# A change to a kernel

A Trainium2 kernel in raw Bass. Each change is traced through the code before it is run; then its result is given, and at the end why.

## The inputs

From the reference program:

~~~python
D_MODEL = 1024
BATCH = 1
SEQ = 256
DEPTH = 2
DEC_BATCH = 8
DEC_SEQ = 8
PAST_LEN = 2048
PAGE_SIZE = 128
A_HEADS = 8
A_HEAD_DIM = 64
A_WIDTH = A_HEADS * A_HEAD_DIM
DECAY_LORA = 64
AAA_LORA = 64
GATE_LORA = 128
A_PROJ = 3 * A_WIDTH + DECAY_LORA + AAA_LORA + GATE_LORA
B_BLOCKS = 8
B_WIDTH = 512
B_BLOCK = B_WIDTH // B_BLOCKS
CONV_W = 4
LRU_C = 8.0
C_HEADS = 4
C_KDIM = 128
C_VDIM = 128
C_KWIDTH = C_HEADS * C_KDIM
C_WIDTH = C_HEADS * C_VDIM
CHUNK = 64
N_IN = A_PROJ + 2 * B_WIDTH + 2 * C_KWIDTH + 2 * C_WIDTH + 3 * D_MODEL
D_FF = 2816
RMS_EPS = 1e-6
GN_EPS = 64e-5
kernel_name = 'hybrid_rwkv7_rglru_hgrn2_decode_step'
~~~

The reference program's inputs, by name, type and shape:

~~~text
x_prompt: float32 [1, 256, 1024]
x_sample: float32 [8, 8, 1024]
state_rwkv: float32 [2, 8, 8, 64, 64]
state_shift: float32 [2, 8, 1792]
state_lru: float32 [2, 8, 512]
state_conv: float32 [2, 8, 3, 512]
state_hgrn: float32 [2, 8, 4, 128, 128]
ffn1_pre_g: float32 [2, 1024]
ffn1_post_g: float32 [2, 1024]
ffn1_wg: float32 [2, 1024, 2816]
ffn1_wu: float32 [2, 1024, 2816]
ffn1_wd: float32 [2, 2816, 1024]
mix_pre_g: float32 [2, 1024]
mix_post_g: float32 [2, 1024]
w_in: float32 [2, 1024, 7936]
rwkv_mu: float32 [2, 1792]
rwkv_w0: float32 [2, 512]
rwkv_w2: float32 [2, 64, 512]
rwkv_a0: float32 [2, 512]
rwkv_a2: float32 [2, 64, 512]
rwkv_g2: float32 [2, 128, 512]
rwkv_k_k: float32 [2, 512]
rwkv_k_a: float32 [2, 512]
rwkv_r_k: float32 [2, 8, 64]
rwkv_ln_g: float32 [2, 512]
rwkv_ln_b: float32 [2, 512]
lru_conv_w: float32 [2, 4, 512]
lru_conv_b: float32 [2, 512]
lru_wa: float32 [2, 8, 64, 64]
lru_ba: float32 [2, 512]
lru_wx: float32 [2, 8, 64, 64]
lru_bx: float32 [2, 512]
lru_lam: float32 [2, 512]
hgrn_lb_logits: float32 [2, 512]
hgrn_norm_g: float32 [2, 512]
proj_a: float32 [2, 512, 1024]
proj_b: float32 [2, 512, 1024]
proj_c: float32 [2, 512, 1024]
w_out: float32 [2, 1024, 1024]
ffn2_pre_g: float32 [2, 1024]
ffn2_post_g: float32 [2, 1024]
ffn2_wg: float32 [2, 1024, 2816]
ffn2_wu: float32 [2, 1024, 2816]
ffn2_wd: float32 [2, 2816, 1024]
~~~

## The kernel

This version passes the check below. Parts that the changes do not touch are left out, as marked.

~~~python
from contextlib import ExitStack
import numpy as np
import concourse.bass as bass
from concourse import mybir
F32 = mybir.dt.float32
F32R = mybir.dt.float32r
U32 = mybir.dt.uint32
ALU = mybir.AluOpType
ACT = mybir.ActivationFunctionType
AX = mybir.AxisListType
P = 128
D = 1024
KD = D // P
L = 2
TP = 256
NB = 8
TS = 8
T = TP + NB * TS
DFF = 2816
KF = DFF // P
CH = 64
NCH = T // CH
HP = 4
BLK = 2048
EPS = 1e-6
GN_EPS = 64e-5
EM05 = float(np.exp(-0.5))
B_F1, B_A, B_B, B_C, B_G0, B_G1, B_PROJ, B_OUT, B_F2, NBLK = 0, 34, 42, 46, 54, 58, 66, 72, 76, 110
NFF = 2 * (B_A - B_F1)
Q_F1, Q_A, Q_B, Q_C, Q_G0, Q_G1, Q_PROJ, Q_OUT, Q_F2, NPAIR = 0, 26, 34, 38, 46, 50, 58, 70, 74, 100
PARAMS = [("ffn1_pre_g", 8), ("ffn1_post_g", 8), ("mix_pre_g", 8), ("mix_post_g", 8), ("ffn2_pre_g", 8),
# ... lines 32 to 34 left out
PCOL = {}
# ... lines 36 to 39 left out
NPARAM = _n
# ... lines 41 to 66 left out
CONST_AT = constants()[1]
NCONST = sum(w for _, w in CONST_AT.values())
def trunk(nc, xT, wstream, smallw, params, logits, consts, st_shift, st_rwkv, st_lru, st_conv, st_hgrn,
          yT, o_shift, o_rwkv, o_lru, o_conv, o_hgrn):
    ctx = ExitStack()
    with ctx:
        def sb(name, *shape):
            return ctx.enter_context(nc.sbuf_tensor(name, [P, *shape], F32))
        def shared(name, *shape, views=()):
            with ExitStack() as before:
                split = [before.enter_context(nc.sbuf_tensor(n, [P, *s], F32R)) for n, s in views]
            return sb(name, *shape), *split
        def sem(name):
            return ctx.enter_context(nc.semaphore(name))
        cst = sb("cst", NCONST)
        def const(name, *shape):
            a, w = CONST_AT[name]
            v = cst[:, a:a + w]
            return v.rearrange("p (a b) -> p a b", a=shape[0]) if shape else v
# ... lines 86 to 102 left out
        E = sb("E", 5, NCH, P)
        YE = sb("YE", NCH, P)
# ... lines 105 to 126 left out
        spc = sb("spc", 6, 4)
        ov, hfh, hfl, *whi = shared("ov", 64, T, views=[("hfh", (KF, T)), ("hfl", (KF, T)), ("whi0", (BLK,)), ("whi1", (BLK,))])
        gs, h32 = ov[:, 60:62, :], ov[:, 62:64, :]
        gate, pbc, oa, lo = ov[:, 0:24, :], ov[:, 24:48, :], ov[:, 48:52, :], ov[:, 52:64, :]
# ... lines 131 to 137 left out
        def chunks(v):
            return v.rearrange("p (c s) -> p c s", c=NCH)
# ... lines 140 to 145 left out
        def streams(v):
            return v.rearrange("p (b v) -> p b v", b=NB)
# ... lines 148 to 159 left out
        XPW = 3 + TP + NB * (3 + TS)
        xp = pair[:, :, :].rearrange("p a t -> p (a t)")[:, 0:4 * XPW].rearrange("p (k n) -> p k n", k=4)
        xc, lr, li, la = sq[:, 0:4, :], sq[:, 4:8, :], ho[:, 0:4, :], ho[:, 4:8, :]
        lth, lb_, lge = lo[:, 0:4, :], lo[:, 4:8, :], lo[:, 8:12, :]
        merged = pbc[:, 12:20, :]
        dps = ctx.enter_context(nc.psum_tensor("dps", [P, 4, 512], F32))
        mx = ctx.enter_context(nc.psum_tensor("mx", [P, 4, 512], F32))
# ... lines 167 to 181 left out
        S = {n: sem(n) for n in names}
        w_loaded = [sem("w_loaded0"), sem("w_loaded1")]
        pair_free = [sem("pair_free0"), sem("pair_free1")]
        def pcol(name, i, n=1):
            a = PCOL[name]
            return prm[:, a + i:a + i + n] if isinstance(i, int) else prm[:, bass.ds(i + a, n)]
        def tiles_at(t, i, n):
            return t[:, i:i + n, :] if isinstance(i, int) else t[:, bass.ds(i, n), :]
        def tile_at(t, i):
            return t[:, i, :] if isinstance(i, int) else t[:, bass.ds(i, 1), :].rearrange("p a t -> p (a t)")
        def wait_block(eng, l, j):
            eng.wait_ge(S["block_done"], l * NBLK + (j + 3))
        def wait_apart(eng, name, value):
            value = eng.to_reg(value)
            eng.wait_ge(S["const_loaded"], 16)
            eng.wait_ge(S[name], value)
# ... lines 198 to 202 left out
            def load(l, i, b, s):
                sp.dma_start(raw[s][:, :], wstream[bass.ds(l * NBLK + i * 2 + (b + s), 1), :, :]
                             .rearrange("a p n -> (a p) n")).then_inc(w_loaded[s], 16)
# ... lines 206 to 222 left out
        def _(pool):
# ... lines 224 to 227 left out
            def lay(t, l):
                return t[bass.ds(l, 1)]
            with pool.Fori(0, L) as l:
# ... lines 231 to 263 left out
                with pool.Fori(0, 4) as p:
                    n = l * 4 + p
                    wait_apart(pool, "oc_ready", n + 1)
                    pool.dma_start(hs[:, :, :], st_hgrn[bass.ds(n, 1)].rearrange("a p b v -> (a p) b v"))\
                        .then_inc(S["hs_loaded"], 16)
# ... lines 269 to 280 left out
        def _(pe):
            pe.sem_inc(S["block_done"], 2)
            pe.wait_ge(S["const_loaded"], 16)
            def block_in(l, half, s):
                pe.wait_ge(w_loaded[s], (l * (NBLK // 2) + half) * 16 + 16)
            def pair_wait(l, qhalf, s):
                pe.wait_ge(pair_free[s], l * (NPAIR // 2) + qhalf + 1)
            def tiles(s, kt, width, src, half, cols=(0, 1), col0=0, fresh=None):
                w = raw[s][:, 0:kt * width].rearrange("p (k n) -> p k n", k=kt)
                for c in cols:
                    for k in range(kt):
                        if fresh and c == 0 and k % 2 == 0:
                            u_wait(*fresh, k)
                        m = pe.matmul(dps[:, 2 * half + c, 0:T], w[:, k, (col0 + c) * P:(col0 + c + 1) * P],
                                      src[:, k, :], start=k == 0, stop=k == kt - 1, skip_group_check=True)
                return m
            def norm_sum(l, idx, turns=range(4)):
                for j in turns:
                    pe.wait_ge(S["sq_ready"], l * 24 + (4 * idx + j + 1))
                    for k in (2 * j, 2 * j + 1):
                        m = pe.matmul(mx[:, 3, 0:T], ones, sq[:, k, :], start=k == 0, stop=k == KD - 1,
                                      skip_group_check=True)
                    if j == 3:
                        m.then_inc(S["sum_done"], 1)
            def u_wait(l, n, k):
                pe.wait_ge(S["u_ready"], l * 12 + (4 * n + k // 2 + 1))
            def dense(l, b, q, turns, n_in=None):
                with pe.Fori(0, turns) as i:
                    for s in range(2):
                        block_in(l, i + b // 2, s)
                        pair_wait(l, i + q // 2, s)
                        tiles(s, KD, 256, u, s, fresh=None if n_in is None or s else (l, n_in))\
                            .then_inc(S["block_done"], 1)
            def split_tiles(s, kt, hi, lo_, half, first=True, last=True, k0=0, fresh=None):
                wh, wl = (v[s][:, 0:kt * 256].rearrange("p (k n) -> p k n", k=kt) for v in (whi, wlo))
                for c in range(2):
                    for k in range(kt):
                        if fresh and c == 0 and k % 2 == 0:
                            u_wait(*fresh, k)
                        for i, (w, v) in enumerate(((wh, hi), (wh, lo_), (wl, hi))):
                            m = pe.matmul(dps[:, 2 * half + c, 0:T], w[:, k, c * P:(c + 1) * P], v[:, k0 + k, :],
                                          start=first and k == 0 and i == 0, stop=last and k == kt - 1 and i == 2,
                                          skip_group_check=True)
                return m
            def ffn(l, b, q, f):
                def split_in(i, j):
                    pe.wait_ge(S["lo_ready"], l * NFF + i * 2 + (B_A * f + j + 3))
                norm_sum(l, 4 * f)
                with pe.Fori(0, KF // 2) as i:
                    for s in range(2):
                        split_in(i, s)
                        pair_wait(l, i + q // 2, s)
                        split_tiles(s, KD, uh[:, :, :], ul[:, :, :], s, fresh=None if s else (l, 2 * f))\
                            .then_inc(S["block_done"], 1)
                for j in range(12):
                    half, part = j // 3, j % 3
                    pe.wait_ge(S["lo_ready"], l * NFF + (B_A * f + KF + j + 3))
                    if part == 0:
                        pair_wait(l, (q + KF + half) // 2, half % 2)
                    pe.wait_ge(S["h_ready"], l * 22 + (11 * f + 1 + (4, 8, 11)[part]))
                    split_tiles(j % 2, 8 if part < 2 else 6, hfh, hfl, half % 2, first=part == 0, last=part == 2,
                                k0=8 * part).then_inc(S["block_done"], 1)
                    if j in (4, 7, 10):
                        norm_sum(l, 4 * f + 1, (j // 3 - 1,))
                norm_sum(l, 4 * f + 1, (3,))
            def key_sums(l, p):
                n = l * HP + p
                pe.wait_ge(S["kksq_ready"], n + 1)
                pe.matmul(mx[:, 3, 0:T], blk, kksq, start=True, stop=True).then_inc(S["kn_done"], 1)
                pe.wait_ge(S["rkr_ready"], n + 1)
                pe.matmul(mx[:, 1, 0:T], blk, rkr, start=True, stop=True).then_inc(S["rk_done"], 1)
            def attention(l, p, chunks_):
                n = l * HP + p
                for c in chunks_:
                    if c >= 2:
                        pe.wait_ge(S["abq_ready"], n * 5 + (c - 1))
                    pe.matmul(mx[:, c % 2, 0:256], E[:, 2, c, :], E[:, 0:2, c, :], start=True, stop=True,
                              skip_group_check=True)
                    pe.matmul(mx[:, c % 2, 256:512], E[:, 3, c, :], E[:, 0:2, c, :], start=False, stop=True,
                              skip_group_check=True).then_inc(S["abq_done"], 1)
            def rwkv_pair(l, p, more):
                n = l * HP + p
                def filler(f):
                    s, c = f // 2, f % 2
                    if c == 0:
                        block_in(l, p + B_C // 2, s)
                        pair_wait(l, p + Q_C // 2, s)
                    m = tiles(s, KD, 256, u, s, cols=(c,))
                    if c == 1:
                        m.then_inc(S["block_done"], 1)
# ... lines 371 to 465 left out
                    attention(l, p + 1, (4,))
            def hgrn_head(l, p):
                n = l * 4 + p
                SPAN = [(0, P), (P, 2 * P), (2 * P, T)]
                def filler(f):
                    s, c = f // 2, f % 2
                    if c == 0:
                        block_in(l, p + B_G1 // 2, s)
                        pair_wait(l, p + Q_G1 // 2, s)
                    m = tiles(s, KD, 256, u, s, cols=(c,))
                    if c == 1:
                        m.then_inc(S["block_done"], 1)
                pe.wait_ge(S["hsig_ready"], n + 1)
                for c, (a, b) in enumerate(SPAN):
                    m = pe.transpose(mx[0:b - a, 2, c * P:(c + 1) * P], hv[:, a:b], ident)
                m.then_inc(S["ht_done"], 1)
                filler(0)
                pe.wait_ge(S["hq_ready"], n + 1)
                for a, b in SPAN:
                    m = pe.matmul(mx[0:b - a, 0, a:b], hk[:, a:b], hq[:, a:b], start=True, stop=True)
                m.then_inc(S["att_done"], 1)
                for li in range(7):
                    pe.wait_ge(S["qk_ready"], n * 7 + (li + 1))
                    for a, b in SPAN if li < 3 else SPAN[:2]:
                        m = pe.matmul(mx[0:b - a, (li + 1) % 2, a:b], ks[:, a:b], qp[:, a:b], start=True, stop=True)
                    m.then_inc(S["att_done"], 1)
                    if li in (0, 2, 4):
                        filler(1 + li // 2)
                pe.wait_ge(S["hkt_ready"], n + 1)
                for c, (a, b) in enumerate(SPAN):
                    m = pe.transpose(mx[0:b - a, 3, c * P:(c + 1) * P], ks[:, a:b], ident)
                m.then_inc(S["ht_done"], 1)
                pe.wait_ge(S["ht_ready"], n * 2 + 2)
                pe.matmul(mx[:, 2, 0:P], kt3[:, 0, :], vt3[:, 0, :], start=True, stop=True)
                pe.matmul(mx[:, 2, P:2 * P], kt3[:, 1, :], vt3[:, 1, :], start=True, stop=True)\
                    .then_inc(S["hst1_done"], 1)
                pe.wait_ge(S["hb_ready"], n + 1)
                for j in range(2):
                    m = pe.matmul(mx[:, j, :], kt3[0:CH, 2, :], hvb[0:CH, 4 * j:4 * j + 4, :], start=True, stop=True)
                m.then_inc(S["hst_done"], 1)
                pe.wait_ge(S["hst1_ready"], n + 1)
                pe.wait_ge(S["hs_loaded"], n * 16 + 16)
                pe.matmul(mx[:, 3, 0:P], vt3[:, 0, :], att[:, 0:P], start=True, stop=True)
                pe.matmul(mx[:, 3, P:2 * P], vt3[:, 1, :], att[:, P:2 * P], start=True, stop=False)
                pe.matmul(mx[:, 3, P:2 * P], hst[:, 0, :], qp[:, P:2 * P], start=False, stop=True)
                pe.matmul(mx[:, 3, 2 * P:T], vt3[0:CH, 2, :], att[0:CH, 2 * P:T], start=True, stop=False)
                for b in range(NB):
                    t0 = TP + b * TS
                    m = pe.matmul(mx[:, 3, t0:t0 + TS], hs[:, b, :], qp[:, t0:t0 + TS], start=False, stop=b == NB - 1)
                m.then_inc(S["o_done"], 1)
                pe.wait_ge(S["osq_ready"], n + 1)
                pe.matmul(mx[:, 2, 0:T], ones, osq, start=True, stop=True).then_inc(S["om_done"], 1)
            with pe.Fori(0, L) as l:
                ffn(l, B_F1, Q_F1, 0)
                norm_sum(l, 2)
                dense(l, B_A, Q_A, 3, n_in=1)
                for s in range(2):
                    block_in(l, B_A // 2 + 3, s)
                    pair_wait(l, Q_A // 2 + 3, s)
                    tiles(s, KD, P, u, s, cols=(0,)).then_inc(S["block_done"], 1)
                dense(l, B_B, Q_B, 1)
                pe.wait_ge(S["sw_loaded"], l * 16 + 16)
                pe.wait_ge(S["lora_act_ready"], l + 1)
                for kind in range(3):
                    if kind:
# ... lines 531 to 545 left out
                for kind in range(2):
                    if kind:
                        pe.wait_ge(S["lgate_ready"], l * 2 + 1)
                    for j in range(4):
                        m = pe.matmul(mx[:, j, 0:T], sw[:, 2 + kind, j * P:(j + 1) * P], xc[:, j, :], start=True, stop=True)
# ... lines 551 to 554 left out
                pe.wait_ge(S["ob_ready"], l + 1)
                pe.wait_ge(S["oc_ready"], l * 4 + 5)
                for br, src in enumerate((oa, ob, oc)):
                    for s in range(2):
# ... lines 559 to 573 left out
        def _(act):
            def fn(out, in_, f, **kw):
                return nc.scalar.activation(out, in_, f, **kw)
# ... lines 577 to 580 left out
            act.wait_ge(S["lgexp_in"], 1)
            fn(lgt[:, 2:4, :], lgt[:, 0:2, :], ACT.Exp).then_inc(S["lgexp_out"], 1)
            def root(l, idx):
                act.wait_ge(S["sum_done"], l * 6 + (idx + 1))
                fn(rt[:, :], mx[:, 3, 0:T], ACT.Sqrt, scale=1.0 / D, bias=epst[:, 0:1]).then_inc(S["rt_ready"], 1)
            def norm(l, idx):
                for j in range(4):
                    act.wait_ge(S["x_new"], l * 12 + (4 * (idx // 2) + j + 1))
                    fn(sq[:, 2 * j:2 * j + 2, :], x[:, 2 * j:2 * j + 2, :], ACT.Square).then_inc(S["sq_ready"], 1)
                root(l, idx)
            def read_squared(l, j, s, k):
                wait_block(act, l, j)
                src = dps[:, 2 * s:2 * s + 2, 0:T]
                fn(sq[:, k:k + 2, :], src, ACT.Square).then_inc(S["sq_ready"], 1)
                fn(ho[:, k:k + 2, :], src, ACT.Copy).then_inc(pair_free[s], 1)
            def split_hi(l, i, j, s, f):
                act.wait_ge(w_loaded[s], (l * (NBLK // 2) + i + ((0, B_F2)[f] + j) // 2) * 16 + 16)
                wait_block(act, l, i * 2 + ((0, B_F2)[f] + j - 2))
                fn(whi[s][:, :], raw[s][:, :], ACT.Copy).then_inc(S["hi_ready"], 1)
            def read_pair(l, j, s, dst, f, n=2):
                wait_block(act, l, j)
                return fn(dst, dps[:, 2 * s:2 * s + n, 0:T], f)
            def ffn(l, b, f):
                for s in range(2):
                    split_hi(l, 0, s, s, f)
                norm(l, 4 * f)
                for j in range(4):
                    act.wait_ge(S["uf_ready"], l * 8 + (4 * f + j + 1))
                    fn(uh[:, 2 * j:2 * j + 2, :], u[:, 2 * j:2 * j + 2, :], ACT.Copy)\
                        .then_inc(S["uh_ready"], 1)
                with act.Fori(0, KF // 2) as i:
                    act.wait_ge(S["h_ready"], l * 22 + i + (11 * f + 1))
                    read_pair(l, i * 2 + b, 0, gs[:, :, :], ACT.Silu).then_inc(pair_free[0], 1)
                    for s in range(2):
                        split_hi(l, i, 2 + s, s, f)
                for j in range(12):
                    if j % 3 == 2:
                        read_squared(l, b + KF + j, j // 3 % 2, j // 3 * 2)
                    if j < 10:
                        split_hi(l, 0, KF + j + 2, j % 2, f)
                root(l, 4 * f + 1)
            def key_square(n):
                act.wait_ge(S["kk0_ready"], n + 1)
                fn(kksq, kk0, ACT.Square).then_inc(S["kksq_ready"], 1)
            def key_norm(n):
                act.wait_ge(S["kn_done"], n + 1)
                fn(nrm, mx[:, 3, 0:T], ACT.Sqrt).then_inc(S["norm_ready"], 1)
            def decays(n):
                act.wait_ge(S["cumm_ready"], n + 1)
                fn(gam, cum, ACT.Exp)
                fn(igam, cum, ACT.Exp, scale=-1.0)
                fn(gamm, cumm, ACT.Exp).then_inc(S["gam_ready"], 1)
                for h in range(2):
                    r = slice(CH * h, CH * h + CH)
                    m = fn(E[r, 4, :, r], chunks(xs[r, 2, :]), ACT.Copy)
                m.then_inc(S["ve_ready"], 1)
            def rwkv_pair(l, p, more):
                n = l * HP + p
                act.wait_ge(S["tok_done"], n * 3 + 1)
                fn(btok[:, :, :], chunks(mx23[:, 0:640]), ACT.Copy).then_inc(S["tok_ready"], 1)
                act.wait_ge(S["tok_done"], n * 3 + 2)
                fn(ktok[:, :, :], chunks(mx01[:, 0:640]), ACT.Copy).then_inc(S["tok_ready"], 1)
                act.wait_ge(S["tok_done"], n * 3 + 3)
                fn(vtok[:, :, :], chunks(mx[:, 2, 0:T]), ACT.Copy).then_inc(S["tok_ready"], 1)
                for li in range(1, 6):
                    nch = NCH if li <= 2 else NCH - 1
                    act.wait_ge(S["z_done"], n * 6 + (li + 1))
                    fn(zs[:, 0:nch, :], mx01[:, 0:nch * P].rearrange("p (c s) -> p c s", c=nch), ACT.Copy)\
                        .then_inc(S["z_ready"], 1)
                    if li == 2:
                        read_pair(l, p * 2 + B_C, 0, tiles_at(pbc, p * 4 + 8, 2), ACT.Copy).then_inc(pair_free[0], 1)
                    if li == 3 and more:
                        key_square(n + 1)
                    if li == 4 and more:
                        key_norm(n + 1)
                if more:
                    decays(n + 1)
                act.wait_ge(S["yt_done"], n + 1)
                fn(y_, mx[:, 3, 0:T], ACT.Copy).then_inc(S["yt_ready"], 1)
                act.wait_ge(S["dev_ready"], n + 1)
                fn(ysq, dev, ACT.Square).then_inc(S["devsq_ready"], 1)
                act.wait_ge(S["var_done"], n + 1)
                fn(sd, mx[:, 3, 0:T], ACT.Sqrt, scale=1.0 / CH, bias=epst[:, 1:2]).then_inc(S["sd_ready"], 1)
                read_pair(l, p * 2 + (B_C + 1), 1, tiles_at(pbc, p * 4 + 10, 2), ACT.Copy).then_inc(pair_free[1], 1)
            def hgrn_head(l, p):
                n = l * 4 + p
                act.wait_ge(S["oc_ready"], n + 1)
                for dst, t in ((sgq, 8), (sgf, 12), (sgz, 20)):
                    fn(dst, tile_at(pbc, p + t), ACT.Sigmoid)
                fn(hv, tile_at(pbc, p + 16), ACT.Copy).then_inc(S["hsig_ready"], 1)
                act.wait_ge(S["ht_done"], n * 2 + 1)
                fn(vt3[:, 0:2, :], mx[:, 2, 0:2 * P].rearrange("p (c v) -> p c v", c=2), ACT.Copy)
                fn(vt3[0:CH, 2, :], mx[0:CH, 2, 2 * P:3 * P], ACT.Copy).then_inc(S["ht_ready"], 1)
                read_pair(l, p * 2 + B_G1, 0, tiles_at(gate, p * 4 + 8, 2), ACT.Sigmoid).then_inc(pair_free[0], 1)
                read_pair(l, p * 2 + (B_G1 + 1), 1, tiles_at(gate, p * 4 + 10, 2), ACT.Sigmoid)\
                    .then_inc(pair_free[1], 1)
                act.wait_ge(S["ht_done"], n * 2 + 2)
                fn(kt3[:, 0:2, :], mx[:, 3, 0:2 * P].rearrange("p (c v) -> p c v", c=2), ACT.Copy)
                fn(kt3[0:CH, 2, :], mx[0:CH, 3, 2 * P:3 * P], ACT.Copy).then_inc(S["ht_ready"], 1)
                act.wait_ge(S["o_done"], n + 1)
                fn(osb, mx[:, 3, 0:T], ACT.Copy)
                fn(osq, mx[:, 3, 0:T], ACT.Square).then_inc(S["osq_ready"], 1)
                act.wait_ge(S["om_done"], n + 1)
                fn(hrt, mx[:, 2, 0:T], ACT.Sqrt, scale=1.0 / P, bias=epst[:, 0:1]).then_inc(S["osd_ready"], 1)
            with act.Fori(0, L) as l:
                ffn(l, B_F1, 0)
                act.wait_ge(S["prm_ready"], l + 1)
                norm(l, 2)
                with act.Fori(0, 3) as i:
                    for s in range(2):
                        read_pair(l, i * 2 + (B_A + s), s, tiles_at(pa, i * 4 + 2 * s, 2), ACT.Copy)\
                            .then_inc(pair_free[s], 1)
                for s in range(2):
                    read_pair(l, B_A + 6 + s, s, pa[:, 12 + s:13 + s, :], ACT.Copy, n=1).then_inc(pair_free[s], 1)
                act.drain().then_inc(S["pa_ready"], 1)
                act.wait_ge(S["lora_in_ready"], l + 1)
                fn(bb[0:CH, :], xs[0:CH, 0, :], ACT.Tanh)
                fn(bb[CH:P, :], xs[CH:P, 0, :], ACT.Copy)
                fn(kp, xs[:, 1, :], ACT.Sigmoid).then_inc(S["lora_act_ready"], 1)
                for s in range(2):
                    read_pair(l, B_B + s, s, pbc[:, 2 * s:2 * s + 2, :], ACT.Copy).then_inc(pair_free[s], 1)
                for kind in range(3):
                    act.wait_ge(S["lora_done"], l * 3 + (kind + 1))
# ... lines 704 to 708 left out
                            m = fn(dst, src, ACT.Copy)
                    m.then_inc(S["lora_ready"], 1)
                for s in range(2):
                    read_pair(l, B_B + 2 + s, s, pbc[:, 4 + 2 * s:6 + 2 * s, :], ACT.Copy).then_inc(pair_free[s], 1)
                key_square(l * HP)
                decays(l * HP)
                key_norm(l * HP)
                with act.Fori(0, HP - 1) as p:
                    rwkv_pair(l, p, True)
                rwkv_pair(l, HP - 1, False)
                act.drain().then_inc(S["pbc_ready"], 1)
                act.wait_ge(S["oa_ready"], l * 4 + 5)
                for s in range(2):
                    read_pair(l, B_G0 + s, s, gate[:, 2 * s:2 * s + 2, :], ACT.Sigmoid).then_inc(pair_free[s], 1)
                for kind in range(2):
                    act.wait_ge(S["lg_done"], l * 2 + (kind + 1))
                    for j in range(4):
                        m = fn((lr, li)[kind][:, j, :], mx[:, j, 0:T], ACT.Sigmoid,
                               bias=pcol(("lru_ba", "lru_bx")[kind], j))
                    m.then_inc(S["lgate_ready"], 1)
                for s in range(2):
                    read_pair(l, B_G0 + 2 + s, s, gate[:, 4 + 2 * s:6 + 2 * s, :], ACT.Sigmoid)\
                        .then_inc(pair_free[s], 1)
                fn(spc[:, 0, :], pcol("lru_lam", 0, 4), ACT.Abs)
                act.drain()
                fn(spc[:, 1, :], spc[:, 0, :], ACT.Exp, scale=-1.0)
                act.drain()
                fn(spc[:, 2, :], spc[:, 1, :], ACT.Ln, bias=1.0).then_inc(S["spln_ready"], 1)
                act.wait_ge(S["lam_ready"], l + 1)
                for j in range(4):
                    fn(la[:, j, :], lr[:, j, :], ACT.Exp, scale=spc[:, 4, j:j + 1])
                for j in range(4):
                    m = fn(lth[:, j, :], lr[:, j, :], ACT.Tanh, scale=spc[:, 5, j:j + 1])
                m.then_inc(S["a_ready"], 1)
                fn(lge, pbc[:, 4:8, :], ACT.Gelu_apprx_tanh)
                act.wait_ge(S["b2_ready"], l + 1)
                fn(lth, lb_, ACT.Sqrt).then_inc(S["bs_ready"], 1)
                act.wait_ge(S["ob_ready"], l + 1)
                with act.Fori(0, 4) as p:
                    hgrn_head(l, p)
                for j in range(4):
                    read_squared(l, B_OUT + j, j % 2, 2 * j)
                root(l, 3)
                ffn(l, B_F2, 1)
        @block.vector
        def _(dve):
            def tt(out, a, b, op):
                return nc.vector.tensor_tensor(out, a, b, op)
            def mul(out, a, b):
                return nc.vector.tensor_tensor(out, a, b, ALU.mult)
            def stt(out, in0, scalar, in1, op0, op1):
                return nc.vector.scalar_tensor_tensor(out=out, in0=in0, scalar=scalar, in1=in1, op0=op0, op1=op1)
            def ts(out, in0, s1, op0, s2=None, op1=None):
                if op1 is None:
                    return nc.vector.tensor_scalar(out, in0, s1, None, op0)
                return nc.vector.tensor_scalar(out, in0, s1, s2, op0, op1)
# ... lines 765 to 769 left out
            dve.sem_inc(S["oc_ready"], 1)
# ... lines 771 to 792 left out
            fence()
            def norm_in(l, idx, gname, split=False):
                dve.wait_ge(S["rt_ready"], l * 6 + (idx + 1))
                nc.vector.reciprocal(rs[:, :], rt[:, :])
                fence()
                def low(j):
                    k = slice(2 * j, 2 * j + 2)
                    dve.wait_ge(S["uh_ready"], l * 8 + (idx + j + 1))
                    tt(ul[:, k, :], u[:, k, :], uh[:, k, :].bitcast(F32), ALU.subtract).then_inc(S["u_ready"], 1)
                for j in range(4):
                    for k in (2 * j, 2 * j + 1):
                        m = stt(u[:, k, :], x[:, k, :], pcol(gname, k), rs[:, :], ALU.mult, ALU.mult)
                    m.then_inc(S["uf_ready" if split else "u_ready"], 1)
                    if split and j:
                        low(j - 1)
                if split:
                    low(3)
            def norm_out(l, idx, gname, step):
                dve.wait_ge(S["rt_ready"], l * 6 + (idx + 1))
                nc.vector.reciprocal(rs[:, :], rt[:, :])
                fence()
                for j in range(4):
                    for k in (2 * j, 2 * j + 1):
                        stt(ho[:, k, :], ho[:, k, :], pcol(gname, k), rs[:, :], ALU.mult, ALU.mult)
                    fence()
                    k = slice(2 * j, 2 * j + 2)
                    stt(x[:, k, :], ho[:, k, :], step, x[:, k, :], ALU.mult, ALU.add).then_inc(S["x_new"], 1)
            def ffn(l, b, f):
                names = (("ffn1_pre_g", "ffn1_post_g"), ("ffn2_pre_g", "ffn2_post_g"))[f]
                q = (Q_F1, Q_F2)[f]
                def split_lo(i, j, s):
                    dve.wait_ge(S["hi_ready"], l * NFF + i * 2 + (B_A * f + j + 1))
                    tt(wlo[s][:, :], raw[s][:, :], whi[s][:, :].bitcast(F32), ALU.subtract).then_inc(S["lo_ready"], 1)
                for s in range(2):
                    split_lo(0, s, s)
                norm_in(l, 4 * f, names[0], split=True)
                with dve.Fori(0, KF // 2) as i:
                    split_lo(i, 2, 0)
                    dve.wait_ge(pair_free[0], l * (NPAIR // 2) + i + (q // 2 + 2))
                    wait_block(dve, l, i * 2 + (b + 1))
                    mul(h32, dps[:, 2:4, 0:T], gs[:, :, :]).then_inc(pair_free[1], 1)
                    fence()
                    nc.vector.tensor_copy(tiles_at(hfh, i * 2, 2), h32)
                    fence()
                    tt(tiles_at(hfl, i * 2, 2), h32, tiles_at(hfh, i * 2, 2).bitcast(F32), ALU.subtract)
                    dve.drain().then_inc(S["h_ready"], 1)
                    split_lo(i, 3, 1)
                for j in range(2, 12):
                    split_lo(0, KF + j, j % 2)
                norm_out(l, 4 * f + 1, names[1], 0.5)
            def token_shift(l, src, k0, nk, strided, parts=(0, 1)):
                mu0 = PCOL["rwkv_mu"]
                if strided is None:
                    s, sh, mu = src[:, k0:k0 + nk, :], shift_in[:, k0:k0 + nk, :], prm[:, mu0 + k0:mu0 + k0 + nk]
                else:
                    s = src[:, 0:12, :].rearrange("p (i j) t -> p i j t", i=3)[:, :, bass.ds(strided, 1), :]\
                        .rearrange("p i j t -> p i (j t)")
                    sh = shift_in[:, 0:12, :].rearrange("p (i j) t -> p i j t", i=3)[:, :, bass.ds(strided, 1), :]\
                        .rearrange("p i j t -> p i (j t)")
                    mu = prm[:, mu0:mu0 + 12].rearrange("p (i j) -> p i j", i=3)[:, :, bass.ds(strided, 1)]\
                        .rearrange("p i j -> p (i j)")
                d = dd[:, 0:nk, :]
                ds_, sd_ = (v[:, :, TP:T].rearrange("p i (b t) -> p i b t", b=NB) for v in (d, s))
                if 0 in parts:
                    tt(d[:, :, 1:TP], s[:, :, 0:TP - 1], s[:, :, 1:TP], ALU.subtract)
                    ts(d[:, :, 0:1], s[:, :, 0:1], -1.0, ALU.mult)
                    for i in range(nk):
                        tt(ds_[:, i, :, 1:TS], sd_[:, i, :, 0:TS - 1], sd_[:, i, :, 1:TS], ALU.subtract)
                        tt(ds_[:, i, :, 0], sh[:, i, :], sd_[:, i, :, 0], ALU.subtract)
                    fence()
                if 1 not in parts:
                    return None
                mul(d, d, mu.unsqueeze(2).to_broadcast([P, nk, T]))
                fence()
                return tt(xs[:, 0:nk, :], d, s, ALU.add)
            def half(kind, h, a, b):
                r = slice(CH * h, CH * h + CH)
                return mul(E[r, kind, :, r], chunks(a[r, :]), chunks(b[r, :]))
            r_, k_, v_ = (xs[:, i, :] for i in range(3))
            def prepare(l, p, step):
# ... lines 873 to 876 left out
                elif step == 1:
                    token_shift(l, pa, 0, 3, p, parts=(1,))
                    fence()
                    mul(kk0, k_, pcol("rwkv_k_k", p).to_broadcast([P, T])).then_inc(S["kk0_ready"], 1)
                elif step == 2:
                    ts(logd, tile_at(lo, p), -EM05, ALU.mult)
# ... lines 883 to 887 left out
                elif step == 3:
                    tt(cumm, cum, logd, ALU.subtract).then_inc(S["cumm_ready"], 1)
                    stt(rkr, r_, pcol("rwkv_r_k", p), kp, ALU.mult, ALU.mult).then_inc(S["rkr_ready"], 1)
                elif step == 4:
                    dve.wait_ge(S["rk_done"], n + 1)
# ... lines 893 to 903 left out
            def masks(l, p, chunks_):
                n = l * HP + p
                for c in chunks_:
                    dve.wait_ge(S["abq_done"], n * 5 + (c + 1))
                    mask = mask_p if c < NCH - 1 else mask_s
                    mul(abq[:, c, :, :].rearrange("p (a k) s -> p a (k s)", a=2),
                        mx[:, c % 2, :].rearrange("p (a m) -> p a m", a=2),
                        mask.unsqueeze(1).to_broadcast([P, 2, 2 * P])).then_inc(S["abq_ready"], 1)
            def rwkv_pair(l, p, more):
                n = l * HP + p
                nc.vector.tensor_copy(gchunk[:, :], chunks(gam)[:, 0:NCH - 1, CH - 1])
                nc.vector.tensor_copy(gstream[:, :], gam[:, TP:T].rearrange("p (b t) -> p b t", b=NB)[:, :, TS - 1])
                fence()
                def level_part(li):
                    nch = NCH if li <= 2 else NCH - 1
                    return mul(ao[li % 2][:, 0:nch, :], abq[:, 0:nch, 0, :],
                               level[:, li, :].unsqueeze(1).to_broadcast([P, nch, P]))
# ... lines 921 to 927 left out
                dve.wait_ge(S["z_done"], n * 6 + 1)
                tt(tinv, identb, chunks(mx01[:, 0:640]), ALU.subtract).then_inc(S["t_ready"], 1)
                for li in range(1, 6):
                    nch = NCH if li <= 2 else NCH - 1
# ... lines 932 to 947 left out
                for c in range(NCH - 1):
                    g = gchunk[:, c:c + 1]
                    dve.wait_ge(S["p_done"], n * 4 + (c + 1))
                    ts(pn[:, :], mx[:, 0, 0:CH], -1.0, ALU.mult).then_inc(S["pn_ready"], 1)
                    if c:
                        ts(stg[:, :], st[:, c, :], g, ALU.mult)
# ... lines 954 to 960 left out
                    else:
                        ts(st[:, 1, :], mx[:, 3, 0:CH], g, ALU.mult).then_inc(S["s_ready"], 1)
                    fence()
                    if more:
# ... lines 965 to 973 left out
                def own_stream(src):
                    mul(tmpb, streams(src), maskb)
                    fence()
                    nc.vector.tensor_reduce(ps1[:, :], tmpb.rearrange("p b v -> p v b"), AX.X, ALU.add)
                    fence()
                dve.wait_ge(S["sp_done"], n + 1)
                own_stream(mx[:, 0, :])
                stt(pn[:, :], mx[:, 1, 0:CH], -1.0, ps1[:, :], ALU.mult, ALU.subtract).then_inc(S["spn_ready"], 1)
                if more:
                    for h in range(2):
# ... lines 984 to 1005 left out
                dve.wait_ge(S["mean_done"], n + 1)
                stt(dev, mx[:, 2, 0:T], -1.0 / CH, y_, ALU.mult, ALU.add).then_inc(S["dev_ready"], 1)
                if more:
                    masks(l, p + 1, (0, 1))
# ... lines 1010 to 1024 left out
            def rglru(l):
# ... lines 1026 to 1039 left out
                        for dst, src in ((xc[:, k, 0:TP], xp[:, k, j:j + TP]), (xcs[:, k, :, :], xps[:, k, :, j:j + TS])):
                            if j == 0:
                                m = ts(dst, src, w, ALU.mult, pcol("lru_conv_b", k), ALU.add)
                            else:
                                m = stt(dst, src, w, dst, ALU.mult, ALU.add)
                    if j < 3:
                        fence()
                m.then_inc(S["xc_ready"], 1)
                dve.wait_ge(S["lru_free"], l + 1)
                nc.vector.tensor_copy(conv_out[:, :, 0, :], xp[:, :, TP:TP + 3])
                for k in range(4):
                    nc.vector.tensor_copy(conv_out[:, k, 1:NB + 1, :], xps[:, k, :, TS:TS + 3])
                ts(spc[:, 3, :], pcol("lru_lam", 0, 4), -1.0, ALU.mult, 0.0, ALU.max)
                fence()
                dve.wait_ge(S["spln_ready"], l + 1)
                tt(spc[:, 3, :], spc[:, 3, :], spc[:, 2, :], ALU.add)
                fence()
                ts(spc[:, 4, :], spc[:, 3, :], -8.0, ALU.mult)
                ts(spc[:, 5, :], spc[:, 3, :], 8.0, ALU.mult).then_inc(S["lam_ready"], 1)
                mul(li, li, xc)
                dve.wait_ge(S["a_ready"], l + 1)
                mul(lb_, la, la)
                fence()
                stt(lb_, lb_, 1.0, lth, ALU.add, ALU.mult).then_inc(S["b2_ready"], 1)
                las, lbs = (v[:, :, TP:T].rearrange("p k (b n) -> p k b n", b=NB)[:, :, :, 0] for v in (la, lb_))
                h0 = lru_out[:, :, 1:NB + 1]
                mul(h0, las, lru_in[:, :, :])
                fence()
                mul(la, la, seg_b.unsqueeze(1).to_broadcast([P, 4, T]))
                dve.wait_ge(S["bs_ready"], l + 1)
                mul(lb_, lth, li)
# ... lines 1071 to 1077 left out
                nc.vector.tensor_copy(lru_out[:, :, 1:NB + 1],
                                      lr[:, :, TP:T].rearrange("p k (b n) -> p k b n", b=NB)[:, :, :, TS - 1])\
                    .then_inc(S["lru_out_ready"], 1)
                mul(ob, lr, lge).then_inc(S["ob_ready"], 1)
                nc.vector.tensor_copy(lbc[:, 1, :], tile_at(lbt, l))
                fence()
                ts(lbc[:, 0, :], lbc[:, 1, :], -1.0, ALU.mult, 1.0, ALU.add)
                fence()
            def hgrn_head(l, p):
                n = l * 4 + p
                dve.wait_ge(S["hsig_ready"], n + 1)
# ... lines 1089 to 1094 left out
                nc.vector.tensor_copy(pre, hf)
                ts(hk, hf, -1.0, ALU.mult, 1.0, ALU.add).then_inc(S["hq_ready"], 1)
                def keep(mask, bank, small=True):
                    mask = mask.bitcast(U32)
                    nc.vector.copy_predicated(att[:, 0:TP].rearrange("p (c t) -> p c t", c=2),
                                              mask.unsqueeze(1).to_broadcast([P, 2, P]),
                                              mx[:, bank, 0:TP].rearrange("p (c t) -> p c t", c=2))
                    if small:
                        nc.vector.copy_predicated(att[0:CH, TP:T], mask[0:CH, 0:CH], mx[0:CH, bank, TP:T])
# ... lines 1104 to 1106 left out
                    def part(v, which):
                        return v[:, 0:e].rearrange("p (n w) -> p n w", w=2 * h)[:, :, which * h:which * h + h]
                    def edge(v, which):
                        last = v[:, 0:e].rearrange("p (n w) -> p n w", w=2 * h)[:, :, which * h + h - 1:which * h + h]
                        return last.to_broadcast([P, e // (2 * h), h])
# ... lines 1112 to 1138 left out
                dve.wait_ge(S["hst_done"], n + 1)
                tt(hsn[:, :, :], hsn[:, :, :], streams(mx01), ALU.add).then_inc(S["hsn_ready"], 1)
                dve.wait_ge(S["osd_ready"], n + 1)
                nc.vector.reciprocal(hrs, hrt)
                fence()
                mul(osb, osb, hrs)
                fence()
                stt(tile_at(oc, p), osb, pcol("hgrn_norm_g", p), gzs, ALU.mult, ALU.mult).then_inc(S["oc_ready"], 1)
                fence()
            with dve.Fori(0, L) as l:
                nc.vector.tensor_copy(prm[:, :], tile_at(prm_all, l)).then_inc(S["prm_ready"], 1)
                ffn(l, B_F1, 0)
                norm_in(l, 2, "mix_pre_g")
                dve.wait_ge(S["pa_ready"], l + 1)
                dve.wait_ge(S["shift_loaded"], l * 16 + 16)
                token_shift(l, pa, 12, 2, None).then_inc(S["lora_in_ready"], 1)
                dve.wait_ge(S["shift_free"], l + 1)
                nc.vector.tensor_copy(shift_out[:, :, 0:1], pa[:, :, TP - 1:TP])
                nc.vector.tensor_copy(shift_out[:, :, 1:NB + 1],
                                      pa[:, :, TP:T].rearrange("p k (b n) -> p k b n", b=NB)[:, :, :, TS - 1])\
                    .then_inc(S["shift_out_ready"], 1)
                wait_apart(dve, "lora_ready", l * 3 + 3)
                for step in range(6):
                    prepare(l, 0, step)
                dve.wait_ge(S["gam_ready"], l * HP + 1)
                for kind, a, b in ((0, kksq, gamm), (1, r_, gam), (2, bb, igam), (3, kp, igam)):
# ... lines 1165 to 1175 left out
                for br in range(3):
                    for s in range(2):
                        for half in range(2):
# ... lines 1179 to 1184 left out
                            mul(dst, dps[:, 2 * half:2 * half + 2, 0:T], gate[:, 8 * br + k:8 * br + k + 2, :])\
                                .then_inc(pair_free[half], 1)
                            if br:
                                fence()
# ... lines 1189 to 1193 left out
def tiles_first(a, n):
    a = a.reshape(a.shape[0], n, P, *a.shape[2:])
    return np.moveaxis(a, 2, 1)
def weight_blocks(w, k_parts, width, l):
    w = w[l].reshape(w.shape[1] // P, P, w.shape[2])
    out = []
    for c in range(0, w.shape[2], width):
        k = 0
        for kt in k_parts:
            part = np.moveaxis(w[k:k + kt, :, c:c + width], 0, 1).reshape(P, -1)
            blk = np.zeros((P, BLK), np.float32)
            blk[:, :part.shape[1]] = part
            out.append(blk)
            k += kt
    return out
def kernel(**inputs):
    import concourse.bacc as _bacc
    from concourse.bass_utils import run_bass_kernel_spmd as _run
    I = {k: np.asarray(v) for k, v in inputs.items()}
# ... lines 1213 to 1252 left out
    args = {k: nc.dram_tensor(f"in_{k}", v.shape, F32, kind="ExternalInput").ap() for k, v in arrays.items()}
    args.update({k: nc.dram_tensor(f"out_{k}", s, F32, kind="ExternalOutput").ap() for k, s in outs.items()})
# ... lines 1255 to 1269 left out
~~~

## The check

Each version is built for the chip and then run in the instruction-level simulator with its race detector on. The run must end, and the outputs must be finite and agree with the reference within bounds. A version can fail by a data race, a semaphore race, a deadlock, NaN or inf, wrong values, a read of memory that it has not written, or a refusal by the build. The simulator fills memory that was never written with NaN and refuses most reads of bytes that still belong to an earlier tile. The race detector takes semaphore waits and drains, with what follows from them, as order. Queue order serves between TensorE's matmuls and transposes, except in the row-tile case below; on another engine it does not order a compute instruction's write after an earlier compute instruction's read, whatever the distance. It also counts as data races, when nothing orders them, two engines on one PSUM bank and 32-partition quadrant, reads included; two matmuls from different row tiles of one tiling mode into one bank and quadrant; and two Pool instructions in which different Q7 cores both read or both write the same 16 partitions, the cores being counted from each operand's start partition. A wait on an engine's compute instruction covers its earlier compute instructions. Most reads of SBUF or PSUM bytes last written under another tensor's name are refused, padding included.

## Change 1, to the kernel above

~~~diff
--- before.py
+++ after.py
@@ -489,12 +489,11 @@
                     for a, b in SPAN if li < 3 else SPAN[:2]:
                         m = pe.matmul(mx[0:b - a, (li + 1) % 2, a:b], ks[:, a:b], qp[:, a:b], start=True, stop=True)
                     m.then_inc(S["att_done"], 1)
-                    if li in (0, 2, 4):
-                        filler(1 + li // 2)
                 pe.wait_ge(S["hkt_ready"], n + 1)
                 for c, (a, b) in enumerate(SPAN):
                     m = pe.transpose(mx[0:b - a, 3, c * P:(c + 1) * P], ks[:, a:b], ident)
                 m.then_inc(S["ht_done"], 1)
+                filler(1)
                 pe.wait_ge(S["ht_ready"], n * 2 + 2)
                 pe.matmul(mx[:, 2, 0:P], kt3[:, 0, :], vt3[:, 0, :], start=True, stop=True)
                 pe.matmul(mx[:, 2, P:2 * P], kt3[:, 1, :], vt3[:, 1, :], start=True, stop=True)\
@@ -515,6 +514,8 @@
                 m.then_inc(S["o_done"], 1)
                 pe.wait_ge(S["osq_ready"], n + 1)
                 pe.matmul(mx[:, 2, 0:T], ones, osq, start=True, stop=True).then_inc(S["om_done"], 1)
+                filler(2)
+                filler(3)
             with pe.Fori(0, L) as l:
                 ffn(l, B_F1, Q_F1, 0)
                 norm_sum(l, 2)
@@ -662,18 +663,18 @@
                 act.wait_ge(S["var_done"], n + 1)
                 fn(sd, mx[:, 3, 0:T], ACT.Sqrt, scale=1.0 / CH, bias=epst[:, 1:2]).then_inc(S["sd_ready"], 1)
                 read_pair(l, p * 2 + (B_C + 1), 1, tiles_at(pbc, p * 4 + 10, 2), ACT.Copy).then_inc(pair_free[1], 1)
-            def hgrn_head(l, p):
-                n = l * 4 + p
-                act.wait_ge(S["oc_ready"], n + 1)
+            def head_functions(l, p):
                 for dst, t in ((sgq, 8), (sgf, 12), (sgz, 20)):
                     fn(dst, tile_at(pbc, p + t), ACT.Sigmoid)
                 fn(hv, tile_at(pbc, p + 16), ACT.Copy).then_inc(S["hsig_ready"], 1)
+            def hgrn_head(l, p, more):
+                n = l * 4 + p
                 act.wait_ge(S["ht_done"], n * 2 + 1)
                 fn(vt3[:, 0:2, :], mx[:, 2, 0:2 * P].rearrange("p (c v) -> p c v", c=2), ACT.Copy)
                 fn(vt3[0:CH, 2, :], mx[0:CH, 2, 2 * P:3 * P], ACT.Copy).then_inc(S["ht_ready"], 1)
-                read_pair(l, p * 2 + B_G1, 0, tiles_at(gate, p * 4 + 8, 2), ACT.Sigmoid).then_inc(pair_free[0], 1)
-                read_pair(l, p * 2 + (B_G1 + 1), 1, tiles_at(gate, p * 4 + 10, 2), ACT.Sigmoid)\
-                    .then_inc(pair_free[1], 1)
+                if more:
+                    act.wait_ge(S["hq_ready"], n + 1)
+                    head_functions(l, p + 1)
                 act.wait_ge(S["ht_done"], n * 2 + 2)
                 fn(kt3[:, 0:2, :], mx[:, 3, 0:2 * P].rearrange("p (c v) -> p c v", c=2), ACT.Copy)
                 fn(kt3[0:CH, 2, :], mx[0:CH, 3, 2 * P:3 * P], ACT.Copy).then_inc(S["ht_ready"], 1)
@@ -682,10 +683,18 @@
                 fn(osq, mx[:, 3, 0:T], ACT.Square).then_inc(S["osq_ready"], 1)
                 act.wait_ge(S["om_done"], n + 1)
                 fn(hrt, mx[:, 2, 0:T], ACT.Sqrt, scale=1.0 / P, bias=epst[:, 0:1]).then_inc(S["osd_ready"], 1)
+                for s in range(2):
+                    read_pair(l, p * 2 + (B_G1 + s), s, tiles_at(gate, p * 4 + 8 + 2 * s, 2), ACT.Sigmoid)\
+                        .then_inc(pair_free[s], 1)
             with act.Fori(0, L) as l:
                 ffn(l, B_F1, 0)
                 act.wait_ge(S["prm_ready"], l + 1)
                 norm(l, 2)
+                fn(spc[:, 0, :], pcol("lru_lam", 0, 4), ACT.Abs)
+                act.drain()
+                fn(spc[:, 1, :], spc[:, 0, :], ACT.Exp, scale=-1.0)
+                act.drain()
+                fn(spc[:, 2, :], spc[:, 1, :], ACT.Ln, bias=1.0).then_inc(S["spln_ready"], 1)
                 with act.Fori(0, 3) as i:
                     for s in range(2):
                         read_pair(l, i * 2 + (B_A + s), s, tiles_at(pa, i * 4 + 2 * s, 2), ACT.Copy)\
@@ -718,6 +727,7 @@
                 rwkv_pair(l, HP - 1, False)
                 act.drain().then_inc(S["pbc_ready"], 1)
                 act.wait_ge(S["oa_ready"], l * 4 + 5)
+                fn(lge, pbc[:, 4:8, :], ACT.Gelu_apprx_tanh)
                 for s in range(2):
                     read_pair(l, B_G0 + s, s, gate[:, 2 * s:2 * s + 2, :], ACT.Sigmoid).then_inc(pair_free[s], 1)
                 for kind in range(2):
@@ -729,23 +739,19 @@
                 for s in range(2):
                     read_pair(l, B_G0 + 2 + s, s, gate[:, 4 + 2 * s:6 + 2 * s, :], ACT.Sigmoid)\
                         .then_inc(pair_free[s], 1)
-                fn(spc[:, 0, :], pcol("lru_lam", 0, 4), ACT.Abs)
-                act.drain()
-                fn(spc[:, 1, :], spc[:, 0, :], ACT.Exp, scale=-1.0)
-                act.drain()
-                fn(spc[:, 2, :], spc[:, 1, :], ACT.Ln, bias=1.0).then_inc(S["spln_ready"], 1)
                 act.wait_ge(S["lam_ready"], l + 1)
                 for j in range(4):
                     fn(la[:, j, :], lr[:, j, :], ACT.Exp, scale=spc[:, 4, j:j + 1])
                 for j in range(4):
                     m = fn(lth[:, j, :], lr[:, j, :], ACT.Tanh, scale=spc[:, 5, j:j + 1])
                 m.then_inc(S["a_ready"], 1)
-                fn(lge, pbc[:, 4:8, :], ACT.Gelu_apprx_tanh)
                 act.wait_ge(S["b2_ready"], l + 1)
                 fn(lth, lb_, ACT.Sqrt).then_inc(S["bs_ready"], 1)
                 act.wait_ge(S["ob_ready"], l + 1)
-                with act.Fori(0, 4) as p:
-                    hgrn_head(l, p)
+                head_functions(l, 0)
+                with act.Fori(0, 3) as p:
+                    hgrn_head(l, p, True)
+                hgrn_head(l, 3, False)
                 for j in range(4):
                     read_squared(l, B_OUT + j, j % 2, 2 * j)
                 root(l, 3)
@@ -1049,13 +1055,7 @@
                 nc.vector.tensor_copy(conv_out[:, :, 0, :], xp[:, :, TP:TP + 3])
                 for k in range(4):
                     nc.vector.tensor_copy(conv_out[:, k, 1:NB + 1, :], xps[:, k, :, TS:TS + 3])
-                ts(spc[:, 3, :], pcol("lru_lam", 0, 4), -1.0, ALU.mult, 0.0, ALU.max)
-                fence()
-                dve.wait_ge(S["spln_ready"], l + 1)
-                tt(spc[:, 3, :], spc[:, 3, :], spc[:, 2, :], ALU.add)
-                fence()
-                ts(spc[:, 4, :], spc[:, 3, :], -8.0, ALU.mult)
-                ts(spc[:, 5, :], spc[:, 3, :], 8.0, ALU.mult).then_inc(S["lam_ready"], 1)
+                dve.wait_ge(S["lgate_ready"], l * 2 + 2)
                 mul(li, li, xc)
                 dve.wait_ge(S["a_ready"], l + 1)
                 mul(lb_, la, la)
@@ -1149,6 +1149,13 @@
                 nc.vector.tensor_copy(prm[:, :], tile_at(prm_all, l)).then_inc(S["prm_ready"], 1)
                 ffn(l, B_F1, 0)
                 norm_in(l, 2, "mix_pre_g")
+                ts(spc[:, 3, :], pcol("lru_lam", 0, 4), -1.0, ALU.mult, 0.0, ALU.max)
+                fence()
+                dve.wait_ge(S["spln_ready"], l + 1)
+                tt(spc[:, 3, :], spc[:, 3, :], spc[:, 2, :], ALU.add)
+                fence()
+                ts(spc[:, 4, :], spc[:, 3, :], -8.0, ALU.mult)
+                ts(spc[:, 5, :], spc[:, 3, :], 8.0, ALU.mult).then_inc(S["lam_ready"], 1)
                 dve.wait_ge(S["pa_ready"], l + 1)
                 dve.wait_ge(S["shift_loaded"], l * 16 + 16)
                 token_shift(l, pa, 12, 2, None).then_inc(S["lora_in_ready"], 1)
~~~

### Trace

1. The hunks in order.
 - PE `hgrn_head`: the fillers after levels 0, 2, 4 go. `filler(1)` follows the `kt3` transposes; `filler(2)` and `filler(3)` follow the `om_done` matmul. Touched: dps halves, `w_loaded`, `pair_free`, `block_done`.
 - ACT `hgrn_head`: the `oc_ready` wait goes. The sigmoids and the `hv` copy become `head_functions`, issued for head p+1 inside head p after a `hq_ready` wait. They write `sgq`, `sgf`, `sgz`, `hv` and increment `hsig_ready`.
 - ACT: both gate `read_pair` calls move behind `osd_ready`.
 - ACT: the `spc` Abs/Exp/Ln chain moves up behind `norm(l, 2)`; the `lge` Gelu moves up behind the `oa_ready` wait.
 - ACT: heads are peeled: `head_functions(l, 0)`, three trips with more, one without.
 - DVE: the `spc` 3..5 arithmetic moves behind `norm_in(l, 2)`; `rglru` gains a wait on `lgate_ready`.

2. Do the moved fillers deadlock? At head p, `filler(0)` waits `pair_free[0]` at `l*50 + p + 25 + 1`, which head p-1's final s=0 read supplies. ACT's s=0 read in head p waits on the block finished by `filler(1)`, issued before `om_done`. The s=1 read waits on `filler(3)`, which follows `om_done` but waits only on `w_loaded[1]` and head p-1's `pair_free[1]`. The four fillers still issue two blocks in order 0, 1. The SP load loop is left out, yet the block counts keep their order. No cycle shows.

3. Is the late gate write seen by the merge? Formerly `osd_ready` followed the gate writes on ACT; now it precedes them. DVE's merge reads `gate[:, 8 * br + k ...]`, and the last head writes gate 20..23. The writes increment `pair_free[0]` and `pair_free[1]`. Projection matmuls reuse those dps halves, so a PE wait on `pair_free` would carry the order to DVE through `block_done`. Those PE lines are partly left out. Nothing printed contradicts this order.

4. The `spc` move. ACT has waited `prm_ready` before reading `lru_lam`; drains separate Abs, Exp and Ln; DVE waits `spln_ready` before reading row 2. In layer 1, DVE's rewriting of rows 4 and 5 follows layer 0's ACT reads through many waits, `a_ready` among them. ACT then waits `lam_ready` before the scaled Exp. The old `spln_ready` wait in `rglru` came behind the gate sigmoids and also ordered `mul(li, li, xc)`; the new wait `lgate_ready >= l*2 + 2` restores this, since its second increment follows the `li` writes.

5. The Gelu move. `lge` is `lo[:, 8:12, :]`, ov rows 60..63, also used in the decay and gate phase. ACT first waits `oa_ready >= l*4 + 5`, behind the four RWKV head pairs. Its input `pbc[:, 4:8, :]` came from ACT itself, with a drain before. DVE's `ob` product needs `bs_ready`, which follows it on ACT.

6. WAR on the early `head_functions(l, p + 1)`. `hv` is read by the PE transposes; ACT has waited `ht_done >= n*2 + 1`, whose increment is on the last of the three. `sgq` and `sgf` feed lines 1089 to 1094, left out, in front of the `hq_ready` increment. Where `gzs` is made from `sgz` is not printed. Left open, not used for the verdict.

7. WAR on the rest of ACT's head without `oc_ready`. `osb` and `hrt` of head p-1 are read by DVE before that head's `oc` write. ACT writes them in head p behind `o_done` and `om_done`, which PE reaches after `qk_ready` increments from DVE's head p, later than head p-1 on DVE. `vt3` and `kt3` readers on PE precede head p's transposes, which increment `ht_done`. Closed.

8. What else did `hsig_ready` order? It is PE's only wait at the head's start:
 `pe.wait_ge(S["hsig_ready"], n + 1)`
 `pe.transpose(mx[0:b - a, 2, c * P:(c + 1) * P], hv[:, a:b], ident)`
 The transposes write mx bank 2 on partitions 0..127. At the end of the head before, PE writes bank 2 with the `ones`/`osq` matmul and ACT reads it:
 `fn(hrt, mx[:, 2, 0:T], ACT.Sqrt, ...).then_inc(S["osd_ready"], 1)`
 Formerly head 1's `hsig_ready` increment came after this read in ACT order, behind `oc_ready` as well. So PE's transpose was behind it.

9. By hand with l=0, heads 0 and 1. ACT: `head_functions(0, 0)` makes `hsig_ready` 1. In head 0, after the `vt3` copies and `hq_ready >= 1`, `head_functions(0, 1)` makes it 2. Only later come the `kt3` copies, the `osb`/`osq` reads, and the Sqrt read of bank 2 behind `om_done >= 1`. PE: the `om_done` matmul, `filler(2)`, `filler(3)`, then head 1's `hsig_ready >= 2`, already met, then transposes into bank 2.

10. Does a filler close the gap? `filler(2)` waits `pair_free[1] >= 0 + 25 + 1 = 26`, the release from before head 0's own s=1 read, so it does not name the Sqrt. `block_in(..., 1)` waits on a weight load for that block; the load feeds these fillers and cannot need ACT's later s=1 read of their result. `filler(3)` adds no wait because c is 1. Head 1's `filler(0)` does wait for head 0's s=0 gate read, behind the Sqrt, but it stands after the transposes. The 16 filler matmuls give time, not order. The middle trip, head 1 to 2, is identical: `hsig_ready` reaches 3 before head 1's Sqrt. After head 3 there is no early function call, so the last trip lacks the gap.

11. Do the accesses count as conflicting? Same bank 2, same quadrants, overlapping columns 0..319, a TensorE write against a ScalarE read. The Trainium skill's PSUM page says the hardware does not arbitrate such a pair and asks for semaphore guarding by bank and quadrant. The other bank reuses are held: bank 3 by `osq_ready`, banks 0 and 1 by `hq_ready` from DVE after its `mx01` read.

12. Weighing: the counts balance and no value changes in the printed lines. The certain fault is head p+1's bank-2 transpose against head p's Sqrt read, unordered on the printed dependencies and met first between heads 0 and 1 of layer 0. The `sgz` reading place is only possible. The forecast is a data race on PSUM.

Verdict before the run: it fails with a data race (chance of passing: 6 in 100).

### Result

The version failed with a data race.

~~~text
PsumBankConflict: PSUM bank conflict (core 0): PE WRITE(mx) and the earlier Activation READ(mx) both use PSUM bank 6, partitions 0-31, and nothing orders them: the earlier instruction is Activation instruction #216 and engine PE is only synchronized with Activation instructions through #215.
Prior Instruction I-3866 : ACT Activation wait:S[om_done]>=R[Activation_tmp_3810] out=[dt.float32@tmp_set+1920:[[4160, 128], [1, 320]]] in=[dt.float32@mx_set+1024:[[2048, 128], [1, 320]], dt.float32@epst_set:[[2, 128], [1, 1]], 0.0078125, 0] func=ActivationFunctionType.Sqrt  update:S[osd_ready]++1
Current Instruction I-2088 :  PE Matmult wait:S[hsig_ready]>=R[PE_tmp_2085] out=[dt.float32@mx_set+1024:[[2048, 128], [1, 128]]] in=[dt.float32@cst_set:[[2504, 128], [1, 128]], dt.float32@tmp_set+3200:[[4160, 128], [1, 128]]] start_tensor_calc=True stop_tensor_calc=True is_transpose=True tile_size=(128, 128) tile_position=(0, 0) 
~~~

## Trying a fix

Steps 8 to 10 found this fault: Activation #216, the `hrt` Sqrt, reads bank 6 (`mx` bank 2), while PE's `hv` transpose waits only on `hsig_ready`, reaching #215. PE needs that Sqrt's `osd_ready`; waiting after `filler(3)` keeps both fillers ahead and the count positive.

~~~diff
--- before.py
+++ after.py
@@ -517,4 +517,5 @@
                 filler(2)
                 filler(3)
+                pe.wait_ge(S["osd_ready"], n + 1)
             with pe.Fori(0, L) as l:
                 ffn(l, B_F1, Q_F1, 0)
~~~

`osd_ready` rises once per head on the Sqrt, so `n + 1` names this head's read before the next head's transposes. The Sqrt needs only `om_done`, which PE has already issued, so no cycle arises. The risk is a second fault: the early `head_functions` may overwrite `sgz` or a buffer that shares its space while DVE still needs it. Those lines are left out; the `hq_ready` wait likely covers them. Chance of passing: 77 in 100.

The patched version passed the check.

The run confirms that waiting for the Sqrt removes the race; the patched version was not run on a chip. It cures the fault by naming the bank's last reader. The text of the try is wrong that `hsig_ready` reaches #215: that increment stands before the `kt3` copies, the `osb` copy and the `osq` Square on ACT. PE is ordered as far as the Square, the activation just before the Sqrt, by its `osq_ready` wait in front of the `om_done` matmul. It gives up the overlap of the next head's `hv` transposes with that Sqrt. After head 3 the wait adds nothing, since PE waits for `oc_ready` at `l * 4 + 5` anyway. The forecast's fear about `sgz` was a guess at left-out lines; the check found no such fault.

## Why change 1 failed

The deciding rule is stated with the check: two engines may not use one PSUM bank and 32-partition quadrant unless something orders them.

Before the change, ACT copied head p+1's `hv` with `.then_inc(S["hsig_ready"], 1)` after head p's Sqrt, so PE's wait on that count covered the read.

The Trainium skill's PSUM page says such a collision is not arbitrated. Whether 16 filler matmuls keep the accesses apart on a chip was not run.

The trace in hindsight. Steps 8 to 10 decided it: the early `hsig_ready`, the hand count reaching 2 before the Sqrt, and the test of the fillers.

Step 2 is false for one head: "which head p-1's final s=0 read supplies" fails at head 0, where the `B_G0 + 2 + s` read with s=0 supplies 26. Its "head p-1's `pair_free[1]`" fails there in the same way, since the `B_G0 + 2 + s` read with s=1 supplies it; and the waits that step 2 gives to `filler(3)` stand in `filler(2)`, as step 10 says. The deadlock conclusion is unaffected.

Steps 3 and 6 rested partly on left-out lines (the projection on PE; where `gzs` is made). The patched version leaves both places unchanged, so the checker finds no race there. Its pass also bears out, in the simulator and not on a chip, the deadlock conclusion of step 2 and steps 4, 5 and 7. For step 7 the added wait changes nothing: `osd_ready` comes before DVE's reads of `osb` and `hrt`, so their order against ACT's next writes still comes from the `qk_ready` chain.

To carry over. When a semaphore increment is hoisted earlier on its engine, list every access on that engine which the increment used to cover and no longer does. Check that each conflicting access behind the wait, in PSUM by bank and quadrant, is still ordered after it, by another wait or by what follows from one.
